# A change to a kernel

A Trainium2 kernel in raw Bass. Each change is traced through the code before it is run; then its result is given, and at the end why.

## The inputs

From the reference program:

~~~python
D_MODEL = 1024
BATCH = 1
SEQ = 512
DEPTH = 2
CHUNK = 64
N_EVEN = (DEPTH + 1) // 2
N_ODD = DEPTH // 2
GLA_HEADS = 4
GLA_DK = 64
GLA_DV = 128
GLA_GATE_RANK = 16
GLA_TAU = 16.0
SWA_Q_HEADS = 8
SWA_KV_HEADS = 2
SWA_HEAD_DIM = 64
SWA_WINDOW = 128
SWA_WINDOW_CHUNKS = SWA_WINDOW // CHUNK
ROPE_THETA = 10000.0
GDN_HEADS = 8
GDN_DK = 128
GDN_DV = 128
CONV_K = 4
CONV_CH = 2 * GDN_HEADS * GDN_DK + GDN_HEADS * GDN_DV
D_FF = ((8 * D_MODEL + 3 * 256 - 1) // (3 * 256)) * 256
ALPHA = (2 * DEPTH) ** 0.25
BETA_INIT = (8 * DEPTH) ** -0.25
LN_EPS = 1e-5
RMS_EPS = 1e-6
EVEN_WIDTHS = (GLA_HEADS * GLA_DK, GLA_HEADS * GLA_DK, GLA_HEADS * GLA_DV, GLA_GATE_RANK,
               GLA_HEADS * GLA_DV, SWA_Q_HEADS * SWA_HEAD_DIM, SWA_KV_HEADS * SWA_HEAD_DIM,
               SWA_KV_HEADS * SWA_HEAD_DIM)
EVEN_IN = sum(EVEN_WIDTHS)
EVEN_MIX = GLA_HEADS * GLA_DV + SWA_Q_HEADS * SWA_HEAD_DIM
ODD_WIDTHS = (CONV_CH, GDN_HEADS, GDN_HEADS, GDN_HEADS * GDN_DV)
def setup_inputs(seed: int = 0) -> dict:
    key = jax.random.key(seed)
    ks = jax.random.split(key, 24)
    f32 = jnp.float32
    nrm = lambda kk, shape, scale: jax.random.normal(kk, shape, f32) * scale
    dt0 = jnp.exp(jax.random.uniform(ks[10], (N_ODD, GDN_HEADS), f32, math.log(1e-3), math.log(1e-1)))
    return {
        'x': nrm(ks[0], (BATCH, SEQ, D_MODEL), 1.0),
        'ev_w_in': nrm(ks[1], (N_EVEN, D_MODEL, EVEN_IN), D_MODEL ** -0.5),
        'ev_gla_w_a2': nrm(ks[2], (N_EVEN, GLA_GATE_RANK, GLA_HEADS * GLA_DK), GLA_GATE_RANK ** -0.5),
        'ev_gla_b_a': nrm(ks[3], (N_EVEN, GLA_HEADS * GLA_DK), 0.1),
        'ev_gla_norm_g': 1.0 + nrm(ks[4], (N_EVEN, GLA_HEADS * GLA_DV), 0.02),
        'ev_swa_sinks': nrm(ks[5], (N_EVEN, SWA_Q_HEADS), 1.0),
        'ev_w_out': nrm(ks[6], (N_EVEN, EVEN_MIX, D_MODEL), BETA_INIT * EVEN_MIX ** -0.5),
        'od_w_in': nrm(ks[7], (N_ODD, D_MODEL, ODD_IN), D_MODEL ** -0.5),
        'od_conv_w': nrm(ks[8], (N_ODD, CONV_K, CONV_CH), CONV_K ** -0.5),
        'od_a_log': jnp.log(jax.random.uniform(ks[9], (N_ODD, GDN_HEADS), f32, 1.0, 16.0)),
        'od_dt_bias': dt0 + jnp.log(-jnp.expm1(-dt0)),
        'od_norm_g': 1.0 + nrm(ks[11], (N_ODD, GDN_DV), 0.02),
        'od_w_out': nrm(ks[12], (N_ODD, ODD_MIX, D_MODEL), BETA_INIT * ODD_MIX ** -0.5),
        'ffn_w_gate': nrm(ks[13], (DEPTH, D_MODEL, D_FF), D_MODEL ** -0.5),
        'ffn_w_up': nrm(ks[14], (DEPTH, D_MODEL, D_FF), D_MODEL ** -0.5),
        'ffn_w_down': nrm(ks[15], (DEPTH, D_FF, D_MODEL), BETA_INIT * D_FF ** -0.5),
        'ln1_g': 1.0 + nrm(ks[16], (DEPTH, D_MODEL), 0.02),
        'ln1_b': nrm(ks[17], (DEPTH, D_MODEL), 0.02),
        'ln2_g': 1.0 + nrm(ks[18], (DEPTH, D_MODEL), 0.02),
        'ln2_b': nrm(ks[19], (DEPTH, D_MODEL), 0.02),
    }
def setup_inputs(seed=0):
    import zlib
    import numpy as np
    out = dict(_drawn_inputs(seed))
    spreads = {}
    factors = {'ev_gla_w_a2': 3.332,
     'ev_gla_b_a': 8.0,
     'ev_gla_norm_g': 8.0,
     'ev_swa_sinks': 8.0,
     'od_norm_g': 67.017}
    for name, (base, spread) in spreads.items():
        noise = np.random.default_rng([zlib.crc32(name.encode()), seed]).standard_normal(out[name].shape)
        drawn = base * np.exp(spread * noise) if base else spread * noise
        out[name] = jnp.asarray(drawn.astype(out[name].dtype))
    for name, factor in factors.items():
        out[name] = (out[name] * factor).astype(out[name].dtype)
    return out
~~~

## The kernel

This version passes the check below. Parts that the changes do not touch are left out, as marked.

~~~python
from contextlib import ExitStack
import numpy as np
import concourse.bass as bass
from concourse import mybir
F32 = mybir.dt.float32
F32R = mybir.dt.float32r
I32 = mybir.dt.int32
ALU = mybir.AluOpType
ACT = mybir.ActivationFunctionType
AX = mybir.AxisListType.X
P = 128
D = 1024
SEQ = 512
NT = SEQ // P
KD = D // P
CH = 64
# ... lines 17 to 22 left out
GH, GDK, GDV, GRANK, TAU = 4, 64, 128, 16, 16.0
QH, KVH, HD = 8, 2, 64
RH = HD // 2
GDN_H = 8
# ... lines 27 to 41 left out
SB = 32
# ... lines 43 to 52 left out
        last = i // (2 * lv) * (2 * lv) + lv - 1
# ... lines 54 to 75 left out
        k0 = 0
# ... lines 77 to 109 left out
BLOCKS_AT, ROWS_FROM = 12, 13
CONV_ORDER = [part * KD + n for part in (1, 0, 2) for n in range(KD)]
# ... lines 112 to 114 left out
EVEN_FILLERS = [[("gr", t)] for t in range(NT)]
TAIL_FILLERS = {0: [("mix", 0, 0, 0), ("mix", 0, 0, 1)], 1: [("mix", 1, 0, 2)]}
# ... lines 117 to 122 stand in the diff
    def ln(i):
        u.extend(("xT", i, k) for k in range(KD))
# ... lines 125 to 129 left out
    u += [("sq", t) for t in tiles] + [("skv", t) for t in tiles] + [("const", 0), ("const", 1)]
    u += [("gq", 0), ("gq", 1), ("gk", 0), ("gk", 1), ("ga",)]
    for t in tiles:
        u += [("qT", t), ("kT", t)]
# ... lines 134 to 144 stand in the diff
    ln(2)
    for i, n in enumerate(CONV_ORDER):
# ... lines 147 to 174 left out
    u += [("mix", 1, half, t) for half in range(2) for t in tiles if ("mix", 1, half, t) not in FILLED]
# ... lines 176 to 178 left out
    uses, slots, turn, ring = [0] * 8, {}, 0, list(range(8))
    for key in u:
# ... lines 181 to 186 left out
        elif key == TAIL_FILLERS[1][0]:
            free = [slots[k][0] for k in (("ds", NT - 1, 64), ("oT", 1, NT - 2, 0), ("oT", 1, NT - 2, 1))]
            ring, turn = free + [b for b in ring if b not in free], 0
        if key in held:
            b = held[key]
        else:
            b = ring[turn % len(ring)]
            turn += 1
        slots[key] = (b, uses[b])
        uses[b] += 1
    return slots
def trunk_kernel(nc, A, out):
    blocks = weight_plan(A)
    NB = len(blocks)
    slot = unit_plan()
    first_block = {}
# ... lines 203 to 205 left out
    with ctx:
        base = (nc.sbuf_base + 63) // 64 * 64
        here = [base]
        def sb(name, shape, dt=F32, at=None):
            size = (int(np.prod(shape[1:])) * 4 + 31) // 32 * 32
            off = here[0] if at is None else at
            if at is None:
                here[0] += size
            assert off + size <= nc.sbuf_usable_end, (name, off + size)
            return nc.alloc_sbuf_tensor_at(name, shape, dt, offset=off)
# ... lines 216 to 218 left out
        x_hi = sb("x_hi", [P, KD, SEQ], F32R)
        x_lo = sb("x_lo", [P, KD, SEQ], F32R)
# ... lines 221 to 223 left out
        eye = sb("eye", [P, P])
# ... lines 225 to 250 left out
        oms = sb("oms", [P, GDN_H])
        ones = sb("ones", [P, 1])
# ... lines 253 to 260 stand in the diff
        g_q = sb("g_q", [P, 2, SEQ])
        g_k = sb("g_k", [P, 2, SEQ])
        g_kd = sb("g_kd", [P, 2, SEQ])
        g_B = sb("g_B", [P, 2, SEQ])
# ... lines 265 to 267 left out
        g_r = sb("g_r", [P, NT, GH * GDV])
# ... lines 269 to 278 left out
        rope = sb("rope", [P, NT, 2, RH])
        r_tmp = sb("r_tmp", [P, 4, QH, RH])
# ... lines 281 to 293 stand in the diff
        ln_rows = sb("ln_rows", [P, 2, D])
        f_ab = sb("f_ab", [P, 4, SEQ])
# ... lines 296 to 319 left out
        OO = sb("OO", [P, GDN_H, P])
# ... lines 321 to 330 left out
        t_dram = nc.dram_tensor("t_blocks", (P, SB, 2, SB), F32).ap()
# ... lines 332 to 349 left out
        def bank(key):
            return banks[slot[key][0]]
        def full(e, key):
            if e is nc.vector or e is nc.scalar:
                e.drain()
            e.wait_ge(bank_full[slot[key][0]], slot[key][1] + 1)
        def taken(e, key):
            e.wait_ge(bank_taken[slot[key][0]], slot[key][1] + 1)
        def take(ins, key):
            ins.then_inc(bank_taken[slot[key][0]], 1)
# ... lines 360 to 376 left out
        for b, (name, k0, nk, width, _) in enumerate(blocks):
            last = b + 1 == NB or blocks[b + 1][0] != name
# ... lines 379 to 393 left out
                block_end.append((bank_full[slot[key][0]], slot[key][1] + 1))
        s = {n: sem(n) for n in (
# ... lines 396 to 402 stand in the diff
            "q_decayed", "edl_ready", "kd_ready", "ov_ready", "or_ready", "o_scaled", "o_odd",
        )}
# ... lines 405 to 414 left out
        tile_cols = [slice(t * P, (t + 1) * P) for t in range(NT)]
# ... lines 416 to 418 left out
        def _(sp):
            def load_block(b):
                name, k0, nk, width, view = blocks[b]
# ... lines 422 to 424 left out
                sp.dma_start(dst, view).then_inc(w_landed[b % 2], 16)
            for k in range(KD):
                sp.dma_start(x_fm[:, k, :], A["x_fm"][k * P:(k + 1) * P, :]).then_inc(x_fm_landed[k], 16)
# ... lines 428 to 442 left out
            for dst, src in small:
                sp.dma_start(dst, src).then_inc(consts, 16)
            sp.wait_ge(s["a2_cleared"], 1)
            for q in range(P // SB):
                sp.dma_start(g_a2[q * SB:q * SB + GRANK, :], A["ev_gla_w_a2"][0]).then_inc(consts, 16)
# ... lines 448 to 460 left out
            at = [2]
            load_until(first_block[("gk",)])
            low_part_there(sp, 0, KD - 2)
# ... lines 464 to 470 stand in the diff
            load_ln(2)
            def load_rows(t):
                if t == 0:
                    sp.wait_ge(s["dec_rows_out"], 32)
                    sp.wait_ge(s["arg32"], 2)
                else:
                    sp.wait_ge(s["e_ready"], 2 * t)
                    sp.wait_ge(s["gt_arg"], 2 * t)
# ... lines 479 to 484 left out
            sp.wait_ge(s["t_blk_ready"], 1)
            sp.dma_start(t_dram[:, :, 1, :], t_blkT).then_inc(s["t_blk_out"], 16)
            sp.wait_ge(s["t_blk_ready"], 2)
            sp.dma_start(t_dram[:, :, 0, :], t_blk).then_inc(s["t_blk_out"], 16)
            sp.wait_ge(s["t_blk_out"], 32)
            def load_blocks(t):
                if t:
                    load_rows(t)
                    sp.wait_ge(s["blocks_spread"], t)
                    full(sp, ("ds", t - 1, 32))
                for q in range(P // SB):
                    src = t_dram[q * SB + t * GDN_H:q * SB + (t + 1) * GDN_H, :, :, :].rearrange("h i a c -> i h a c")
# ... lines 497 to 516 left out
        def _(pool):
            def split_lo(b):
                for i, c in enumerate(pieces(b)):
                    pool.wait_ge(w_hi_ready, split_count(b, i))
                    pool.tensor_tensor(w_lo[:, b % 2, c], w_raw[:, b % 2, c], w_hi[:, b % 2, c].bitcast(F32),
                                       ALU.subtract).then_inc(w_lo_ready, 1)
# ... lines 523 to 557 left out
            def delta_rule():
                pool.wait_ge(consts, 16 * (N_CONST + N_CONST_ODD))
                pool.wait_ge(s["x_affine"], 4 * NT)
                for t in range(NT):
# ... lines 562 to 584 left out
                    for name in (("og", 1), ("mix", 1, 0)):
                        if t == SPLIT_IN[name]:
# ... lines 587 to 593 stand in the diff
                    for t in range(NT):
# ... lines 595 to 600 stand in the diff
                    full(pool, ("xT", i, KD - 1))
# ... lines 602 to 610 left out
        def _(act):
            steps = [0]
            split = [0]
            def link(ins):
                steps[0] += 1
                ins.then_inc(s["act_step"], 1)
                act.wait_ge(s["act_step"], steps[0])
            def split_to(b):
                while split[0] <= min(b, NB - 1):
                    i = split[0]
                    act.wait_ge(w_landed[i % 2], 16 * (i // 2 + i % 2))
                    if i >= 2:
                        act.wait_ge(*block_end[i - 2])
                        low_weights_all(act, i - 2)
                    for c in pieces(i):
                        act.activation(w_hi[:, i % 2, c], w_raw[:, i % 2, c], ACT.Copy).then_inc(w_hi_ready, 1)
                    split[0] += 1
            def round_x(i):
                gcol = 32 * ((i + 1) % 2) + 8 * ((i - 1) // 2)
                for k in range(0, KD, 2):
                    full(act, ("xT", i, k))
                    src = bank(("xT", i, k))[:, :]
                    g, v = lnc[:, gcol + k:gcol + k + 1], lnc[:, gcol + 16 + k:gcol + 17 + k]
                    act.activation(x_hi[:, k, :], src, ACT.Identity, scale=g, bias=v).then_inc(s["x_hi_ready"], 1)
# ... lines 635 to 638 left out
                    act.activation(x_hi[:, k + 1, :], f_ab[:, (k + 1) % 4, :], ACT.Copy).then_inc(s["x_hi_ready"], 1)
            def layer_norm(i):
                for t in range(NT):
                    act.wait_ge(s["ln_var"], NT * (i - 1) + t + 1)
                    act.activation(rstd[:, t:t + 1], mv[:, t, 1:2], ACT.Sqrt, bias=eps[:, 0:1])\
# ... lines 644 to 651 stand in the diff
                    b = first_block[("gate", layer, f)]
                    split_to(b + 1)
# ... lines 654 to 660 left out
                    for j in range(2):
                        taken(act, ("up", layer, f + j))
                        act.activation(h_hi[:, f + j, :], f_ab[:, 2 + j, :], ACT.Copy).then_inc(s["h_hi_ready"], 1)
                    split_to(b + 3)
            def fm4(key):
                return bank(key)[:, :].rearrange("p (k n) -> p k n", k=4)
# ... lines 667 to 671 left out
            def round_first(k):
                act.wait_ge(x_fm_landed[k], 16)
                act.activation(x_hi[:, k, :], x_fm[:, k, :], ACT.Copy).then_inc(s["x_hi_ready"], 1)
            for kk, c in enumerate(pieces(0)):
                act.wait_ge(w_first[kk], 16)
                act.activation(w_hi[:, 0, c], w_raw[:, 0, c], ACT.Copy).then_inc(s["w_first_hi"], 1)
# ... lines 678 to 690 left out
            act.dma_start(s_vsh[CH:P, :, :], s_v[0:CH, :, :]).then_inc(s["sv_shifted"], 16)
            act.dma_start(s_vsh[0:CH, 1:NT, :], s_v[CH:P, 0:NT - 1, :]).then_inc(s["sv_shifted"], 16)
# ... lines 693 to 702 left out
            split_to(first_block[("gv",)] + 1)
            for t in range(NT):
# ... lines 705 to 749 stand in the diff
            split_to(first_block[("gate", 0, 0)])
# ... lines 751 to 766 left out
            for i, n in enumerate(CONV_ORDER):
                split_to(first_block[("conv", n - n % 2)] + 1)
                full(act, ("conv", n))
                act.activation(conv_acc(i), bank(("conv", n))[:, :], ACT.Copy,
                               scale=convw[:, 9 * KD + n:9 * KD + n + 1]).then_inc(s["conv_raw"], 1)
# ... lines 772 to 888 left out
        def _(dve):
            steps = [0]
            def link(ins):
                steps[0] += 1
                ins.then_inc(s["dve_step"], 1)
                dve.wait_ge(s["dve_step"], steps[0])
            def k4(key):
                return bank(key)[:, :].rearrange("p (k n) -> p k n", k=4)
            def across(col, n):
                return col.unsqueeze(2).broadcast_to([col.shape[0], col.shape[1], n])
            def over_heads(mat, heads):
                return mat.unsqueeze(1).broadcast_to([mat.shape[0], heads, mat.shape[1]])
            def round_x(i):
# ... lines 902 to 907 left out
                for k in range(1, KD, 2):
# ... lines 909 to 911 left out
                    src = bank(("xT", i, k))[:, :]
# ... lines 913 to 918 left out
            def round_o(layer, t):
# ... lines 920 to 927 stand in the diff
                    link(dve.reciprocal(rstd[:, t:t + 1], rstd[:, t:t + 1]))
                    if i == 4:
                        dve.wait_ge(s["ln_landed"], 32 * 4)
                        for h in range(2):
                            c = slice(h * 512, (h + 1) * 512)
                            dve.scalar_tensor_tensor(x_tm[:, t, c], x_tm[:, t, c], mv[:, t, 0:1], ln_rows[:, 0, c],
                                                     ALU.subtract, ALU.mult).then_inc(y_ready[t], 1)
                        for h in range(2):
                            c = slice(h * 512, (h + 1) * 512)
                            dve.wait_ge(y_ready[t], h + 1)
                            dve.scalar_tensor_tensor(x_tm[:, t, c], x_tm[:, t, c], rstd[:, t:t + 1], ln_rows[:, 1, c],
                                                     ALU.mult, ALU.add).then_inc(y_half[t][h], 1)
                        return
                    for h in range(2):
                        c = slice(h * 512, (h + 1) * 512)
                        dve.tensor_scalar(x_tm[:, t, c], x_tm[:, t, c], mv[:, t, 0:1], rstd[:, t:t + 1],
                                          ALU.subtract, ALU.mult).then_inc(s["z_norm"], 1)
# ... lines 945 to 958 left out
            def add_sublayer(i, group, layer, half, t):
# ... lines 960 to 965 left out
                cols = x_tm[:, t, half * 512:(half + 1) * 512]
                take(dve.scalar_tensor_tensor(cols, cols, ALPHA, bank(key)[:, :], ALU.mult, ALU.add), key)
                taken(dve, key)
                dve.bn_stats(stats[:, t, half, :], cols).then_inc(s["half_stats"], 1)
# ... lines 970 to 981 left out
            for k in range(KD):
                if k < 4:
                    c = pieces(0)[k]
                    dve.wait_ge(s["w_first_hi"], k + 1)
                    dve.tensor_tensor(w_lo[:, 0, c], w_raw[:, 0, c], w_hi[:, 0, c].bitcast(F32), ALU.subtract)\
                       .then_inc(s["w_first_lo"], 1)
# ... lines 988 to 994 stand in the diff
                cos = over_heads(rope[:, t, 0, :], heads)
                sin = over_heads(rope[:, t, 1, :], heads)
                a, b, c, d = (r_tmp[:, i, 0:heads, :] for i in range(4))
                dve.tensor_tensor(a, src[:, :, 0:RH], cos, ALU.mult)
                dve.tensor_tensor(b, src[:, :, RH:HD], sin, ALU.mult)
                dve.tensor_tensor(c, src[:, :, RH:HD], cos, ALU.mult)
                link(dve.tensor_tensor(d, src[:, :, 0:RH], sin, ALU.mult))
                dve.tensor_tensor(dst[:, :, 0:RH], a, b, ALU.subtract)
                return dve.tensor_tensor(dst[:, :, RH:HD], c, d, ALU.add)
            for t in range(NT):
                full(dve, ("sq", t))
                dst = q_rot[:, t, :].rearrange("p (h d) -> p h d", h=QH)
                take(rotate(bank(("sq", t))[:, :].rearrange("p (h d) -> p h d", h=QH), dst, t, QH), ("sq", t))
# ... lines 1008 to 1019 stand in the diff
            for n in range(2):
# ... lines 1021 to 1030 left out
                   .then_inc(s["g_scan"], 1)
            dve.wait_ge(s["g_scan"], 2)
# ... lines 1033 to 1039 stand in the diff
            taken(dve, ("gq", 1))
            for e in range(2):
                rows = slice(e * GDK, (e + 1) * GDK)
                dve.tensor_tensor(q_pad[rows, e:GH:2, :], g_q[rows, :, :], g_e[rows, :, :], ALU.mult)\
# ... lines 1044 to 1052 stand in the diff
                for g in range(KVH):
                    key = ("score", t, g)
                    hs = slice(4 * g, 4 * g + 4)
                    full(dve, key)
                    if t == 0:
                        link(dve.memset(k4(key)[0:CH, :, 0:CH], NEG))
# ... lines 1059 to 1065 stand in the diff
                full(dve, ("gattn", t))
                take(dve.copy_predicated(g_at[:, :, :], over_heads(upto[:, :].bitcast(I32), GH),
# ... lines 1068 to 1071 left out
                for c in range(2):
# ... lines 1073 to 1075 left out
                    for h in range(GH):
                        rows = slice((h % 2) * GDK, (h % 2 + 1) * GDK)
                        col = (2 * t + c + 1) * CH - 1
                        ins = dve.scalar_tensor_tensor(
                            g_S[rows, (v + 1) % 2, h // 2, :], g_S[rows, v % 2, h // 2, :],
                            g_e[rows, h // 2, col:col + 1], bank(key)[rows, h * GDV:(h + 1) * GDV],
                            ALU.mult, ALU.add)
                    take(ins, key)
                    taken(dve, key)
# ... lines 1085 to 1116 stand in the diff
            for key in LAST_FILLERS[0]:
                add_sublayer(1, *key)
# ... lines 1119 to 1347 left out
        def _(pe):
            def fill(key):
                b, nth = slot[key]
                if nth:
                    pe.wait_ge(bank_taken[b], nth)
                return bank(key)
            def done(ins, key):
                ins.then_inc(bank_full[slot[key][0]], 1)
# ... lines 1356 to 1407 left out
            def tm_group(name, wait_k, src=xcols, kt=KD, in_turn=False, tiles=range(NT), pair_last=False):
# ... lines 1409 to 1433 left out
                for t, bb in [(0, b), (1, b), (0, b + 1), (1, b + 1)] + [(t, bb) for t in range(2, NT) for bb in (b, b + 1)]:
                    _, k0, nk, width, _v = blocks[bb]
                    for kk in range(nk):
                        if t == 0:
                            weights_there(bb, kk)
                            wait_k(k0 + kk)
# ... lines 1440 to 1444 left out
                pass
            def tile_of(key, k0=0, k1=KD):
# ... lines 1447 to 1453 stand in the diff
                    ins = mm3(ps[:, :], xcols(k, tile_cols[key[-1]]), weights(b + k // 4, k % 4, 0, 512),
                              k == 0, k == KD - 1)
                if key[0] == "mix" and key[-1] == NT - 1 and k1 == 4:
                    ins.then_inc(w_used, 1)
                if k1 == KD:
                    done(ins, key)
# ... lines 1460 to 1462 left out
            def turn_x(i):
                for t in range(NT):
                    for k in range(KD):
                        if k % 4 == 0:
                            pe.wait_ge(s["z_norm"], 2 * (NT * (i - 1) + t) + k // 4 + 1)
                        ps = fill(("xT", i, k)) if t == 0 else bank(("xT", i, k))
                        ins = pe.transpose(ps[:, tile_cols[t]], x_tm[:, t, k * P:(k + 1) * P], eye[:, :])
# ... lines 1470 to 1479 stand in the diff
                    for j in range(4):
                        k = 4 * i + j
                        src = o_tm[:, t % 2, k * P:(k + 1) * P] if layer == 0 else OO[:, k, :]
                        ins = pe.transpose(ps[:, j * P:(j + 1) * P], src, eye[:, :])
# ... lines 1484 to 1490 stand in the diff
                for f in range(0, KF, 2):
# ... lines 1492 to 1513 left out
            for t in range(NT):
                ps = fill(("qT", t))
                taken(pe, ("sq", t))
                for j in range(4):
                    ins = pe.transpose(ps[:, j * P:(j + 1) * P], q_rot[:, t, j * P:(j + 1) * P], eye[:, :])
# ... lines 1519 to 1526 stand in the diff
                ps = fill(("a2", n))
                done(pe.matmul(ps[:, :], g_a2[:, n * P:(n + 1) * P], g_ga[:, :], start=True, stop=True), ("a2", n))
            tm_group(("gv",), no_wait)
            pe.wait_ge(s["k_gated"], 1)
            pe.wait_ge(s["k_decayed"], 1)
            pe.wait_ge(s["q_gated"], 2)
# ... lines 1533 to 1535 left out
            def across_chunks(t, c, ps, start):
                rows = slice(c * CH, (c + 1) * CH)
                cols = slice(t * P + c * CH, t * P + (c + 1) * CH)
                for h in range(GH):
                    pe.matmul(ps[rows, h * GDV:(h + 1) * GDV], q_pad[:, h, cols], g_S[:, c, h // 2, :],
                              start=h == 0, stop=False, skip_group_check=True)
            def chunk_state(t, c):
                rows = slice(c * CH, (c + 1) * CH)
                ps = fill(("gstate", t, c))
                for h in range(GH):
                    dims = slice(h % 2 * GDK, (h % 2 + 1) * GDK)
# ... lines 1547 to 1552 stand in the diff
                    for hh in range(4):
# ... lines 1554 to 1570 stand in the diff
                        cols = slice(t * P + c * CH, t * P + (c + 1) * CH)
# ... lines 1572 to 1579 left out
                if t:
# ... lines 1581 to 1588 stand in the diff
                for h in range(GH):
                    for c in range(2):
                        rows = slice(c * CH, (c + 1) * CH)
# ... lines 1592 to 1622 stand in the diff
                    tile_of(key, k0, k0 + 4)
# ... lines 1624 to 1812 left out
~~~

## The check

Each version is built for the chip and then run in the instruction-level simulator with its race detector on. The run must end, and the outputs must be finite and agree with the reference within bounds. A version can fail by a data race, a semaphore race, a deadlock, NaN or inf, wrong values, a read of memory that it has not written, or a refusal by the build. The simulator fills memory that was never written with NaN and refuses most reads of bytes that still belong to an earlier tile.

## Change 1, to the kernel above

~~~diff
--- before.py
+++ after.py
@@ -117,6 +117,8 @@
 LAST_FILLERS = {0: [("mix", 0, 0, 2)], 1: []}
 FILLED = set(FILLERS.values()) | set(TAIL_FILLERS[0] + TAIL_FILLERS[1] + LAST_FILLERS[0])
 OG_ORDER = [FILLERS[k] for k in sorted(FILLERS) if FILLERS[k][0] == "og"]
+def turned(layer, t, i):
+    return ("sout", t) if (layer, i) == (0, 1) else ("oT", layer, t, i)
 def unit_plan():
     u = []
     tiles = range(NT)
@@ -134,11 +136,11 @@
     u += [("a2", 0), ("a2", 1)] + [("gv", t) for t in tiles]
     for t in tiles:
         u += [("score", t, 0), ("score", t, 1), ("kd", t)] + EVEN_FILLERS[t]
-        u += [("gattn", t), ("gstate", t, 0), ("gout", t), ("gstate", t, 1), ("probT", t, 0), ("probT", t, 1)]
         if t:
-            u += [("oT", 0, t - 1, 0), ("oT", 0, t - 1, 1)]
-        u += [("sout", t)]
-    u += TAIL_FILLERS[0] + [("oT", 0, NT - 1, 0), ("oT", 0, NT - 1, 1)] + LAST_FILLERS[0]
+            u += [("probT", t - 1, 0), ("probT", t - 1, 1), ("oT", 0, t - 1, 0), ("sout", t - 1)]
+        u += [("gattn", t), ("gstate", t, 0), ("gout", t), ("gstate", t, 1)]
+    u += TAIL_FILLERS[0] + [("probT", NT - 1, 0), ("probT", NT - 1, 1), ("sout", NT - 1), ("oT", 0, NT - 1, 0)]
+    u += LAST_FILLERS[0]
     u += [("mix", 0, half, t) for half in range(2) for t in tiles if ("mix", 0, half, t) not in FILLED]
     ln(1)
     ffn(0)
@@ -253,8 +255,7 @@
         eps = sb("eps", [P, 2])
         s_max = sb("s_max", [P, QH])
         s_snk = sb("s_snk", [P, QH])
-        s_den = sb("s_den", [P, QH])
-        g_mu = sb("g_mu", [P, GH])
+        s_den = sb("s_den", [P, 2, QH])
         g_var = sb("g_var", [P, GH])
         ARENA = here[0]
         q_pad = sb("q_pad", [P, GH, SEQ])
@@ -281,13 +282,15 @@
         s_v = sb("s_v", [P, NT, KVH * HD])
         s_vsh = sb("s_vsh", [P, NT, KVH * HD])
         s_qT = sb("s_qT", [P, QH // 2, SEQ])
-        s_kT = sb("s_kT", [P, 2 * KVH, CH + SEQ])
+        s_kT = sb("s_kT", [P, KVH, CH + SEQ])
         q_rot_at = here[0]
         q_rot = sb("q_rot", [P, NT, QH * HD])
-        k_pad = sb("k_pad", [P, NT, 2 * KVH, P])
-        s_p = sb("s_p", [P, 2, 512], at=q_rot_at)
-        s_pT = sb("s_pT", [P, 2, 512], at=q_rot_at + 4096)
-        o_tm = sb("o_tm", [P, 2, D], at=q_rot_at + 8192)
+        k_twice = sb("k_twice", [P, NT, KVH, P])
+        s_p = sb("s_p", [P, 2, KVH, 512], at=q_rot_at)
+        s_pT = sb("s_pT", [P, KVH, 512], at=q_rot_at + 8192)
+        o_tm = sb("o_tm", [P, 2, GH * GDV])
+        g_st = sb("g_st", [P, GH, 6])
+        g_mv = sb("g_mv", [P, GH, 2])
         here[0] = ARENA
         h_hi = sb("h_hi", [P, KF, SEQ], F32R)
         h_lo = sb("h_lo", [P, KF, SEQ], F32R)
@@ -396,7 +399,7 @@
             "eye_landed", "x_landed", "ln_landed", "warm_ready", "w_first_hi", "w_first_lo", "x_hi_ready", "x_lo_even", "x_lo_odd", "z_norm", "half_stats", "ln_stat", "ln_var",
             "x_affine", "out_sent", "act_step", "dve_step", "o_hi_ready", "h_hi_ready", "h_lo_ready",
             "sv_copied", "sv_shifted", "k_rotated", "a2_exp", "a2_mid", "a2_cleared", "g_scan", "g_exp", "g_gate",
-            "k_decayed", "q_gated", "k_gated", "s_shift", "s_prob", "o_var", "o_rstd", "o_even", "gr_ready",
+            "k_decayed", "q_gated", "k_gated", "s_shift", "s_prob", "s_den_ready", "s_weight", "o_var", "o_rstd", "o_even", "gr_ready",
             "ba_landed", "ba_exp", "ba_mid", "g_ready", "dec_ready", "dec_exp", "conv_raw", "conv_silu",
             "dec32", "arg32", "exp32", "a32_ready", "a32_out", "a_blk_in", "a_blk_ready", "ssq_ready", "rk2_ready", "rn_ready", "t_blk_ready", "t_blk_out",
             "blocks_landed", "blocks_spread", "dec_rows_ready", "dec_rows_out", "rows_landed", "e_ready", "gt_arg", "gt_exp", "gate_ready", "o_sq",
@@ -464,7 +467,7 @@
             low_part_there(sp, 0, KD - 1)
             sp.dma_start(x_tm[:, :, :], A["x"][0].rearrange("(t p) d -> p t d", p=P)).then_inc(s["x_landed"], 16)
             load_until(first_block[("gate", 0, 0)] + 1)
-            taken(sp, ("oT", 0, NT - 1, 1))
+            taken(sp, turned(0, NT - 1, 1))
             load_ln(1)
             load_until(first_block[("down", 0, 1)])
             sp.wait_ge(s["x_affine"], 2 * NT)
@@ -587,7 +590,7 @@
                             split_lo(first_block[name])
                             split_lo(first_block[name] + 1)
             for b in range(2, NB):
-                if first_block[("og", 1)] <= b < first_block[("mix", 1, 1)]:
+                if first_block[("og", 1)] <= b < first_block[("mix", 1, 1)] or b == first_block[("mix", 0, 0)]:
                     continue
                 split_lo(b)
                 if b == first_block[("gr",)] + 1:
@@ -595,6 +598,13 @@
                         taken(pool, ("gr", t))
                         pool.tensor_tensor(g_r[:, t, :], g_r[:, t, :], g_norm[:, :], ALU.mult)\
                             .then_inc(s["gr_ready"], 1)
+                        if t == NT - 1:
+                            split_lo(b + 1)
+                        pool.wait_ge(s["s_den_ready"], t + 1)
+                        for g in range(KVH):
+                            p = s_p[:, t % 2, g, :].rearrange("p (h n) -> p h n", h=4)
+                            den = s_den[:, t % 2, 4 * g:4 * g + 4].unsqueeze(2).broadcast_to([P, 4, P])
+                            pool.tensor_tensor(p, p, den, ALU.mult).then_inc(s["s_weight"], 1)
                 if b in affine:
                     i, t = affine[b]
                     n = 2 * (NT * (i - 1) + t)
@@ -644,8 +654,8 @@
                        .then_inc(s["ln_stat"], 1)
             def round_o(layer, t):
                 for i in range(2):
-                    full(act, ("oT", layer, t, i))
-                    act.activation(x_hi[:, 4 * i:4 * i + 4, tile_cols[t]], fm4(("oT", layer, t, i)),
+                    full(act, turned(layer, t, i))
+                    act.activation(x_hi[:, 4 * i:4 * i + 4, tile_cols[t]], fm4(turned(layer, t, i)),
                                    ACT.Copy).then_inc(s["o_hi_ready"], 1)
             def ffn(layer):
                 for f in range(0, KF, 2):
@@ -705,45 +715,47 @@
                 full(act, ("qT", t))
                 take(act.activation(s_qT[:, :, tile_cols[t]], fm4(("qT", t)), ACT.Copy), ("qT", t))
                 full(act, ("kT", t))
-                take(act.activation(s_kT[:, :, CH + t * P:CH + (t + 1) * P], fm4(("kT", t)), ACT.Copy), ("kT", t))
+                take(act.activation(s_kT[:, :, CH + t * P:CH + (t + 1) * P],
+                                    bank(("kT", t))[:, 0:KVH * P].rearrange("p (g n) -> p g n", g=KVH), ACT.Copy), ("kT", t))
             act.wait_ge(s["a2_mid"], 2)
             link(act.activation(g_e[:, :, :], g_kd[:, :, :], ACT.Exp))
             act.activation(g_e[:, :, :], g_e[:, :, :], ACT.Ln, bias=1.0).then_inc(s["a2_exp"], 1)
             act.wait_ge(s["g_scan"], 2)
             act.activation(g_e[:, :, :], g_B[:, :, :], ACT.Exp, scale=1.0 / TAU).then_inc(s["g_exp"], 1)
             act.wait_ge(s["g_gate"], 1)
-            act.activation(s_p[:, :, :], s_p[:, :, :], ACT.Exp, scale=1.0 / TAU).then_inc(s["g_exp"], 1)
+            act.activation(s_p[:, 0, :, :], s_p[:, 0, :, :], ACT.Exp, scale=1.0 / TAU).then_inc(s["g_exp"], 1)
             act.wait_ge(s["k_decayed"], 1)
-            act.activation(s_p[:, :, :], g_B[:, :, :], ACT.Exp, scale=-1.0 / TAU).then_inc(s["g_exp"], 1)
+            act.activation(s_p[:, 0, :, :], g_B[:, :, :], ACT.Exp, scale=-1.0 / TAU).then_inc(s["g_exp"], 1)
             split_to(first_block[("gr",)])
             for t in range(NT):
                 full(act, ("gv", t))
                 take(act.activation(g_v[:, t, :], bank(("gv", t))[:, :], ACT.Copy), ("gv", t))
             split_to(first_block[("gr",)] + 1)
+            def copy_probs(t):
+                for g in range(KVH):
+                    full(act, ("probT", t, g))
+                    take(act.activation(s_pT[:, g, :], bank(("probT", t, g))[:, :], ACT.Copy), ("probT", t, g))
             for t in range(NT):
                 full(act, ("kd", t))
                 take(act.activation(g_kdt[:, :, :], bank(("kd", t))[:, 0:2 * P].rearrange("p (k n) -> p k n", k=2),
                                     ACT.Copy), ("kd", t))
+                if t:
+                    copy_probs(t - 1)
                 for g in range(KVH):
                     act.wait_ge(s["s_shift"], KVH * t + g + 1)
                     act.activation(s_snk[:, 4 * g:4 * g + 4], s_snk[:, 4 * g:4 * g + 4], ACT.Exp)
-                    act.activation(s_p[:, g, :], s_p[:, g, :], ACT.Exp).then_inc(s["s_prob"], 1)
+                    act.activation(s_p[:, t % 2, g, :], s_p[:, t % 2, g, :], ACT.Exp).then_inc(s["s_prob"], 1)
+                if t:
+                    round_o(0, t - 1)
                 for key in EVEN_FILLERS[t]:
                     if key[0] == "gr":
                         full(act, key)
                         take(act.activation(g_r[:, key[1], :], bank(key)[:, :], ACT.Silu), key)
                 if t == NT - 1:
-                    split_to(first_block[("mix", 0, 0)])
-                for g in range(KVH):
-                    full(act, ("probT", t, g))
-                    take(act.activation(s_pT[:, g, :], bank(("probT", t, g))[:, :], ACT.Copy), ("probT", t, g))
-                if t == NT - 1:
                     split_to(first_block[("mix", 0, 0)] + 1)
                 act.wait_ge(s["o_var"], t + 1)
-                act.activation(g_var[:, :], g_var[:, :], ACT.Sqrt, scale=1.0 / GDV, bias=eps[:, 0:1])\
-                   .then_inc(s["o_rstd"], 1)
-                if t:
-                    round_o(0, t - 1)
+                act.activation(g_var[:, :], g_mv[:, :, 1], ACT.Sqrt, bias=eps[:, 0:1]).then_inc(s["o_rstd"], 1)
+            copy_probs(NT - 1)
             round_o(0, NT - 1)
             split_to(first_block[("mix", 0, 1)])
             full(act, ("mix", 0, 0, NT - 1))
@@ -920,8 +932,8 @@
                 for i in range(2):
                     dve.wait_ge(s["o_hi_ready"], 2 * (NT * layer + t) + i + 1)
                     cols = x_hi[:, 4 * i:4 * i + 4, tile_cols[t]].bitcast(F32)
-                    take(dve.tensor_tensor(x_lo[:, 4 * i:4 * i + 4, tile_cols[t]], k4(("oT", layer, t, i)), cols,
-                                           ALU.subtract), ("oT", layer, t, i))
+                    take(dve.tensor_tensor(x_lo[:, 4 * i:4 * i + 4, tile_cols[t]], k4(turned(layer, t, i)), cols,
+                                           ALU.subtract), turned(layer, t, i))
             def layer_norm(i, group, layer):
                 def normalise(t):
                     dve.wait_ge(s["ln_stat"], NT * (i - 1) + t + 1)
@@ -988,7 +1000,6 @@
                 dve.wait_ge(s["x_hi_ready"], k + 1)
                 dve.tensor_tensor(x_lo[:, k, :], x_fm[:, k, :], x_hi[:, k, :].bitcast(F32), ALU.subtract)\
                    .then_inc(s[("x_lo_even", "x_lo_odd")[k % 2]], 1)
-            link(dve.memset(k_pad[:, :, :, :].rearrange("p a b c -> p (a b c)"), 0.0))
             dve.wait_ge(zeroed, 8)
             dve.wait_ge(consts, 16 * N_CONST)
             def rotate(src, dst, t, heads):
@@ -1008,12 +1019,11 @@
             taken(dve, ("sq", NT - 1))
             for t in range(NT):
                 dve.wait_ge(s["sv_copied"], t + 1)
-                even = k_pad[:, t, :, :].rearrange("p (g e) c -> p g e c", e=2)
                 src = bank(("skv", t))[:, 0:KVH * HD].rearrange("p (h d) -> p h d", h=KVH)
-                last = rotate(src, even[:, :, 0, 0:HD], t, KVH)
+                last = rotate(src, k_twice[:, t, :, 0:HD], t, KVH)
                 take(last, ("skv", t))
                 taken(dve, ("skv", t))
-                dve.tensor_copy(even[:, :, 1, HD:P], even[:, :, 0, 0:HD]).then_inc(s["k_rotated"], 1)
+                dve.tensor_copy(k_twice[:, t, :, HD:P], k_twice[:, t, :, 0:HD]).then_inc(s["k_rotated"], 1)
             for i, (dst, n) in enumerate(((lnc, 66), (convw, 96))):
                 full(dve, ("const", i))
                 take(dve.tensor_copy(dst[:, 0:n], bank(("const", i))[:, 0:n]), ("const", i))
@@ -1033,7 +1043,7 @@
             full(dve, ("kT", NT - 1))
             for n in range(2):
                 bv = g_B[:, n, :].rearrange("p (c l) -> p c l", l=CH)
-                ins = dve.tensor_tensor(s_p[:, n, :].rearrange("p (c l) -> p c l", l=CH),
+                ins = dve.tensor_tensor(s_p[:, 0, n, :].rearrange("p (c l) -> p c l", l=CH),
                                         bv[:, :, CH - 1:CH].broadcast_to([P, NC, CH]), bv, ALU.subtract)
             ins.then_inc(s["g_gate"], 1)
             dve.wait_ge(s["g_exp"], 1)
@@ -1044,9 +1054,9 @@
                    .then_inc(s["q_gated"], 1)
             dve.wait_ge(s["g_exp"], 2)
             taken(dve, ("gk", 1))
-            dve.tensor_tensor(g_kd[:, :, :], g_k[:, :, :], s_p[:, :, :], ALU.mult).then_inc(s["k_decayed"], 1)
+            dve.tensor_tensor(g_kd[:, :, :], g_k[:, :, :], s_p[:, 0, :, :], ALU.mult).then_inc(s["k_decayed"], 1)
             dve.wait_ge(s["g_exp"], 3)
-            dve.tensor_tensor(g_k[:, :, :], g_k[:, :, :], s_p[:, :, :], ALU.mult).then_inc(s["k_gated"], 1)
+            dve.tensor_tensor(g_k[:, :, :], g_k[:, :, :], s_p[:, 0, :, :], ALU.mult).then_inc(s["k_gated"], 1)
             def heads4(ap):
                 return ap.rearrange("p (h n) -> p h n", h=4)
             for t in range(NT):
@@ -1059,7 +1069,9 @@
                     link(dve.tensor_reduce(s_max[:, hs], k4(key), AX, ALU.max))
                     link(dve.scalar_tensor_tensor(s_max[:, hs], s_max[:, hs], HD ** -0.5, sinks[:, hs],
                                                   ALU.mult, ALU.max))
-                    take(dve.scalar_tensor_tensor(heads4(s_p[:, g, :]), k4(key), HD ** -0.5,
+                    if t >= 2:
+                        full(dve, ("probT", t - 2, g))
+                    take(dve.scalar_tensor_tensor(heads4(s_p[:, t % 2, g, :]), k4(key), HD ** -0.5,
                                                   across(s_max[:, hs], P), ALU.mult, ALU.subtract), key)
                     dve.tensor_tensor(s_snk[:, hs], sinks[:, hs], s_max[:, hs], ALU.subtract)\
                        .then_inc(s["s_shift"], 1)
@@ -1085,32 +1097,30 @@
                 for g in range(KVH):
                     hs = slice(4 * g, 4 * g + 4)
                     dve.wait_ge(s["s_prob"], KVH * t + g + 1)
-                    link(dve.tensor_reduce(s_den[:, hs], heads4(s_p[:, g, :]), AX, ALU.add))
-                link(dve.tensor_tensor(s_den[:, :], s_den[:, :], s_snk[:, :], ALU.add))
-                link(dve.reciprocal(s_den[:, :], s_den[:, :]))
+                    link(dve.tensor_reduce(s_den[:, t % 2, hs], heads4(s_p[:, t % 2, g, :]), AX, ALU.add))
+                den = s_den[:, t % 2, :]
+                link(dve.tensor_tensor(den, den, s_snk[:, :], ALU.add))
+                dve.reciprocal(den, den).then_inc(s["s_den_ready"], 1)
                 key = ("gout", t)
                 full(dve, key)
-                og = heads4(o_tm[:, t % 2, 0:512])
-                link(dve.tensor_reduce(g_mu[:, :], k4(key), AX, ALU.add))
-                link(dve.tensor_scalar(g_mu[:, :], g_mu[:, :], 1.0 / GDV, None, ALU.mult))
-                take(dve.tensor_tensor(og, k4(key), across(g_mu[:, :], GDV), ALU.subtract), key)
-                taken(dve, key)
-                sq = r_tmp[:, 0:2, :, :].rearrange("p a b c -> p (a b c)")
-                link(dve.tensor_tensor(sq, o_tm[:, t % 2, 0:512], o_tm[:, t % 2, 0:512], ALU.mult))
-                dve.tensor_reduce(g_var[:, :], heads4(sq), AX, ALU.add).then_inc(s["o_var"], 1)
+                for h in range(GH):
+                    ins = dve.bn_stats(g_st[:, h, :], k4(key)[:, h, :])
+                link(ins)
+                for h in range(GH):
+                    ins = dve.bn_aggr(g_mv[:, h, :], g_st[:, h, :])
+                ins.then_inc(s["o_var"], 1)
+                if t:
+                    round_o(0, t - 1)
                 dve.wait_ge(s["o_rstd"], t + 1)
                 link(dve.reciprocal(g_var[:, :], g_var[:, :]))
-                link(dve.tensor_tensor(og, og, across(g_var[:, :], GDV), ALU.mult))
+                for h in range(GH):
+                    ins = dve.tensor_scalar(o_tm[:, t % 2, h * GDV:(h + 1) * GDV], k4(key)[:, h, :], g_mv[:, h, 0:1],
+                                            g_var[:, h:h + 1], ALU.subtract, ALU.mult)
+                take(ins, key)
+                taken(dve, key)
                 dve.wait_ge(s["gr_ready"], t + 1)
-                dve.tensor_tensor(o_tm[:, t % 2, 0:512], o_tm[:, t % 2, 0:512], g_r[:, t, :], ALU.mult)\
+                dve.tensor_tensor(o_tm[:, t % 2, :], o_tm[:, t % 2, :], g_r[:, t, :], ALU.mult)\
                    .then_inc(s["o_even"], 1)
-                key = ("sout", t)
-                full(dve, key)
-                take(dve.tensor_tensor(o_tm[:, t % 2, 512:D].rearrange("p (h n) -> p h n", h=QH),
-                                       bank(key)[:, :].rearrange("p (h n) -> p h n", h=QH),
-                                       across(s_den[:, :], HD), ALU.mult), key)
-                if t:
-                    round_o(0, t - 1)
             for key in TAIL_FILLERS[0]:
                 add_sublayer(1, *key)
             round_o(0, NT - 1)
@@ -1447,7 +1457,7 @@
                 b = first_block[key[:-1]]
                 if key[0] == "mix" and k0 == 0:
                     for i in range(2):
-                        taken(pe, ("oT", key[1], key[-1], i))
+                        taken(pe, turned(key[1], key[-1], i))
                 ps = fill(key) if k0 == 0 else bank(key)
                 for k in range(k0, k1):
                     weights_there(b + k // 4, k % 4)
@@ -1470,10 +1480,9 @@
                         if t == NT - 1:
                             done(ins, ("xT", i, k))
             def turn_o(layer, t):
-                for i in range(2):
+                for i in range(2 if layer else 1):
                     if layer == 0:
                         pe.wait_ge(s["o_even"], t + 1)
-                        taken(pe, ("sout", t))
                     else:
                         pe.wait_ge(s["o_odd"], 2 * t + i + 1)
                     ps = fill(("oT", layer, t, i))
@@ -1484,7 +1493,7 @@
                     done(ins, ("oT", layer, t, i))
             def mix_and_norm(layer):
                 def have(k):
-                    taken(pe, ("oT", layer, NT - 1, k // 4))
+                    taken(pe, turned(layer, NT - 1, k // 4))
                 tm_group(("mix", layer, 1), have, in_turn=True)
                 turn_x(2 * layer + 1)
             def ffn(layer):
@@ -1519,8 +1528,8 @@
                 done(ins, ("qT", t))
                 ps = fill(("kT", t))
                 pe.wait_ge(s["k_rotated"], t + 1)
-                for j in range(4):
-                    ins = pe.transpose(ps[:, j * P:(j + 1) * P], k_pad[:, t, j, :], eye[:, :])
+                for g in range(KVH):
+                    ins = pe.transpose(ps[:, g * P:(g + 1) * P], k_twice[:, t, g, :], eye[:, :])
                 done(ins, ("kT", t))
             taken(pe, ("ga",))
             for n in range(2):
@@ -1547,6 +1556,23 @@
                     ins = pe.matmul(ps[dims, h * GDV:(h + 1) * GDV], g_kdt[rows, h // 2, dims],
                                     g_v[rows, t, h * GDV:(h + 1) * GDV], start=True, stop=True)
                 done(ins, ("gstate", t, c))
+            def turn_probs(t):
+                for g in range(KVH):
+                    pe.wait_ge(s["s_weight"], KVH * t + g + 1)
+                    ps = fill(("probT", t, g))
+                    for j in range(4):
+                        ins = pe.transpose(ps[:, j * P:(j + 1) * P], s_p[:, t % 2, g, j * P:(j + 1) * P], eye[:, :])
+                    done(ins, ("probT", t, g))
+            def windowed(t):
+                out = fill(("sout", t))[:, :].rearrange("p (k c n) -> p k c n", k=4, c=2)
+                for g in range(KVH):
+                    taken(pe, ("probT", t, g))
+                    probs = s_pT[:, g, :].rearrange("p (k e c n) -> p k e c n", k=2, e=2, c=2)
+                    for c, vals in enumerate((s_vsh, s_v)):
+                        for e in range(2):
+                            ins = pe.matmul(out[e * HD:(e + 1) * HD, 2 * g:2 * g + 2, c, :],
+                                            vals[:, t, g * HD:(g + 1) * HD], probs[:, :, e, c, :], start=True, stop=True)
+                done(ins, ("sout", t))
             for t in range(NT):
                 for g in range(KVH):
                     ps = fill(("score", t, g))
@@ -1554,17 +1580,24 @@
                         h = 4 * g + hh
                         for c in range(2):
                             chunk = 2 * t + c
+                            dims = slice(h % 2 * HD, (h % 2 + 1) * HD)
                             ins = pe.matmul(ps[c * CH:(c + 1) * CH, hh * P:(hh + 1) * P],
-                                            s_qT[:, h // 2, chunk * CH:(chunk + 1) * CH],
-                                            s_kT[:, 2 * g + h % 2, chunk * CH:chunk * CH + 2 * CH],
+                                            s_qT[dims, h // 2, chunk * CH:(chunk + 1) * CH],
+                                            s_kT[dims, g, chunk * CH:chunk * CH + 2 * CH],
                                             start=True, stop=True)
                     done(ins, ("score", t, g))
                 ps = fill(("kd", t))
                 for n in range(2):
                     ins = pe.transpose(ps[:, n * P:(n + 1) * P], g_kd[:, n, tile_cols[t]], eye[:, :])
                 done(ins, ("kd", t))
-                for key in EVEN_FILLERS[t]:
-                    tile_of(key, 0, 6)
+                gr = ("gr", t)
+                tile_of(gr, 0, 3)
+                if t:
+                    turn_probs(t - 1)
+                    turn_o(0, t - 1)
+                tile_of(gr, 3, 6)
+                if t:
+                    windowed(t - 1)
                 ps = fill(("gattn", t))
                 for h in range(GH):
                     for c in range(2):
@@ -1581,8 +1614,7 @@
                     taken(pe, ("gstate", t - 1, 1))
                 across_chunks(t, 0, go, True)
                 chunk_state(t, 1)
-                for key in EVEN_FILLERS[t]:
-                    tile_of(key, 6, 8 if t else 7)
+                tile_of(gr, 6, 8)
                 taken(pe, ("gstate", t, 0))
                 across_chunks(t, 1, go, True)
                 taken(pe, ("gattn", t))
@@ -1592,31 +1624,14 @@
                         ins = pe.matmul(go[rows, h * GDV:(h + 1) * GDV], g_at[rows, h, :], g_v[rows, t, h * GDV:(h + 1) * GDV],
                                         start=False, stop=h == GH - 1, skip_group_check=True)
                 done(ins, ("gout", t))
-                for g in range(KVH):
-                    pe.wait_ge(s["s_prob"], KVH * t + g + 1)
-                    ps = fill(("probT", t, g))
-                    for j in range(4):
-                        ins = pe.transpose(ps[:, j * P:(j + 1) * P], s_p[:, g, j * P:(j + 1) * P], eye[:, :])
-                    done(ins, ("probT", t, g))
-                if t:
-                    turn_o(0, t - 1)
-                else:
-                    tile_of(EVEN_FILLERS[0][0], 7, 8)
-                ps = fill(("sout", t))
-                for g in range(KVH):
-                    taken(pe, ("probT", t, g))
-                    for hh in range(4):
-                        h = 4 * g + hh
-                        for c in range(2):
-                            vals = s_vsh if c == 0 else s_v
-                            ins = pe.matmul(ps[c * CH:(c + 1) * CH, h * HD:(h + 1) * HD],
-                                            s_pT[:, g, hh * P + c * CH:hh * P + (c + 1) * CH],
-                                            vals[:, t, g * HD:(g + 1) * HD], start=True, stop=True)
-                done(ins, ("sout", t))
             last = ("mix", 0, 0, NT - 1)
-            for k0 in (0, 4):
-                for key in TAIL_FILLERS[0]:
-                    tile_of(key, k0, k0 + 4)
+            for key in TAIL_FILLERS[0]:
+                tile_of(key, 0, 4)
+            turn_probs(NT - 1)
+            tile_of(TAIL_FILLERS[0][0], 4, 6)
+            windowed(NT - 1)
+            tile_of(TAIL_FILLERS[0][0], 6, 8)
+            tile_of(TAIL_FILLERS[0][1], 4, 8)
             turn_o(0, NT - 1)
             for k0 in (0, 4):
                 for key in LAST_FILLERS[0] + [last]:
~~~

### Trace

1. The diff, in order:
- `turned` names the tile holding half i; for (0, 1) it is `("sout", t)`. `unit_plan` reorders the even units: each t ≥ 1 now has `probT`, `oT` and `sout` of t-1 between `gr` and `gattn`.
- SBUF: `s_den` [P,2,QH]; `g_mu` gone; `s_kT` two planes; `k_twice` for `k_pad`; `s_p` [P,2,KVH,512]; `s_pT` at q_rot_at + 8192; `o_tm`, `g_st`, `g_mv` get their own space.
- Semaphores `s_den_ready`, `s_weight` are added.
- SP waits on `turned(0, NT-1, 1)` before `load_ln(1)`.
- Pool skips block `mix 0 0` at its own turn in the block loop, having split it at t = NT-1 of the `gr` loop, and multiplies `s_p` by `s_den`.
- ACT: `copy_probs(t-1)` and `round_o(0, t-1)` move; the Sqrt reads `g_mv`.
- DVE: `k_twice`, a `probT` wait, bn_stats/bn_aggr, `round_o` moved.
- PE: `turn_probs`, `windowed`, sliced score operands, `gr` in pieces 0..3, 3..6, 6..8, and a new tail.

2. Space. `q_rot` takes 4·512·4 = 8192 bytes and `k_twice` 4·2·128·4 = 4096. `s_p` is 8192 bytes over `q_rot`; `s_pT` is 4096 bytes over exactly `k_twice`. `o_tm` is 4096, `g_st` 96, `g_mv` 32. This stretch totals 16512 bytes against 16384, while `s_kT` falls from 9216 to 4608. The space shrinks.

3. Is `s_p` written while `q_rot` is still read? `full(dve, ("kT", NT - 1))` precedes the first write. PE issues `qT` before `kT`, and its matmuls complete in program order. The same wait covers `k_twice` before `s_pT`.

4. Do the sliced scores read the right rows? `k_twice` carries the key head in columns 0..63 and 64..127, so its transpose has the head on both partition halves. `s_kT[dims, g, ...]` and `s_qT[dims, h // 2, ...]` share `dims`, 0..63 for even h and 64..127 for odd h. Both operands start on the same partition, and the contraction of 64 gives the earlier sum without the padding zeros.

5. `windowed` writes `out[e*HD:(e+1)*HD, 2g:2g+2, c, :]`. For head h = 4g + 2k + e this is row e·64 + d of group 2g + k, the row that transposing column h·64 + d of the old `o_tm` half would give. Output columns split as k=4, c=2, n=64, which fills 512. `probs[:, :, e, c, :]` has 2 by 64 columns. The layout agrees.

6. Pool's multiply: `s_den_ready` ≥ t+1 follows the reciprocal and all of DVE's reductions of `s_p`, and those reductions waited for `s_prob`. The operands are SBUF, legal for GpSimd. PE waits for `s_weight` ≥ KVH·t+g+1. Reuse of half t % 2 waits for `probT` of t-2, and that full means its transposes have read `s_p`. `s_den[:, t % 2]` is rewritten at t+2 after that same wait, which implies Pool is past it.

7. SP's wait: does `sout` 3 taken cover the reading of `o_tm`? DVE's `round_o` handles i=0 first, behind `o_hi_ready` ≥ 7, and ACT raised that only after `oT` 3 0 was full. The take of `sout` 3 comes later in the same queue, so the wait covers it.

8. Bank plan. A ring of eight is in `ring = list(range(8))`, with `b = ring[turn % len(ring)]`. Counting from `score 0 0` as 0 (the true offset only renames banks):
- t=0: score 0, 1; kd 2; gr 3; gattn 4; gstate0 5; gout 6; gstate1 7.
- t=1: score 8, 9; kd 10; gr 11; probT 12, 13; oT 14; sout 15; gattn 16; gstate0 17; gout 18; gstate1 19.
- t=3: score 32, 33; kd 34; gr 35; probT 36, 37; oT 38; sout 39; gattn 40; gstate0 41; gout 42; gstate1 43.

Each position modulo 8 is a bank. PE's printed fills follow this order.

9. Can each t=1 fill get its bank? `probT` 12 reuses gattn 0 (bank 4), taken by DVE. `oT` 14 reuses gout 0 (bank 6), taken at t=0 after `o_rstd`. `sout` 15 reuses gstate1 0 (bank 7), taken. `gattn` 16 reuses score 8, which DVE takes without needing later PE work. `gout` 18 reuses kd 10, taken by ACT at the top of its iteration. `gstate1` 19 reuses position 11, which is `("gr", 1)` on bank 3.

10. Is `gr` 1 taken by then? PE's printed order in iteration t is `tile_of(gr, 0, 3)`, probabilities, `tile_of(gr, 3, 6)`, `windowed`, gattn, `across_chunks(t, 0, go, True)`, `chunk_state(t, 1)`, and only then `tile_of(gr, 6, 8)`. `chunk_state` begins with `ps = fill(("gstate", t, c))`, and `fill` does `pe.wait_ge(bank_taken[b], nth)` with nth counting every earlier use of bank 3, `gr` 1 included. `tile_of` calls `done` only `if k1 == KD`, hence in the 6..8 piece. ACT takes `gr` behind `full(act, key)`. PE therefore waits for ACT's take, ACT waits for PE's done, and that done sits behind PE's own wait. No other engine gives that increment: each tile is taken once.

11. Was this closed before? Formerly `gstate1` stood four places after `gr`. Position +8 was the second `oT` at t ≥ 1, and the next `score` at t=0; both are filled after `gr` ended. At t=0 the new plan also gives distance 4, so iteration 0 runs. The four units moved in front create the distance of 8 from t=1 on.

12. Could left-out lines change this? Lines 181 to 186 are not shown, nor what `held` contains. A ring shorter than eight would not help: with 4 to 7 banks the unit that meets `gr`'s bank is `probT`, `oT`, `sout`, `gattn`, `gstate0` or `gout`, all also filled before `gr` ends. A held bank for these keys would, and no printed line shows one.

13. The tail: `mix 0 0 0` 44 and `mix 0 0 1` 45 stay open over `probT` 46, 47 and `sout` 48, none eight places away. It adds no cycle, but is never reached.

14. Weighing: layouts, aliasing and the Pool handshake close in steps 3 to 7. The cycle in step 10 does not depend on timing; PE would stop in iteration t=1 at the fill of `("gstate", 1, 1)`, with ACT behind it at `full(("gr", 1))`. The forecast is a deadlock, the remaining doubt being the unseen `held` lines.

Verdict before the run: it deadlocks (chance of passing: 8 in 100).

### Result

The version failed with a data race.

~~~text
PsumBankConflict: PSUM bank conflict (core 0): PE WRITE(bank5) and the earlier PE WRITE(bank5) both use PSUM bank 5, partitions 0-31, and nothing orders them: the earlier instruction is PE instruction #445 and engine PE is only synchronized with PE instructions through #348. PSUM collision: two Tensor Engine matmuls from different row tiles (stationary operands at SBUF partitions 0 and 64, tiling mode 64x64) write the same PSUM bank quadrant (partitions 0-63 and 0-63) without ordering. The PE array runs different row tiles of one tiling mode concurrently; on trn2 this is NRT error 1004 (PSUM_COLLISION) at 4 or more fp32 columns per matmul and silently wrong sums at 1-2 columns.
Prior Instruction I-4820 :  PE Matmult wait:S[bank_taken5]>=3 out=[dt.float32@bank5_set:[[512, 64], [1, 128]]] in=[dt.float32@s_kT_111_set:[[1152, 64], [1, 128]], dt.float32@s_qT_110_set:[[2048, 64], [1, 64]]] start_tensor_calc=True stop_tensor_calc=True tile_size=(64, 64) tile_position=(0, 0) 
Current Instruction I-4822 :  PE Matmult out=[dt.float32@bank5_set+128:[[512, 64], [1, 128]]] in=[dt.float32@s_kT_111_set+73728:[[1152, 64], [1, 128]], dt.float32@s_qT_110_set+131072:[[2048, 64], [1, 64]]] start_tensor_calc=True stop_tensor_calc=True tile_size=(64, 64) tile_position=(64, 0) 
~~~

## Trying a fix

Both writes are scores. I-4820 reads `s_qT` and `s_kT` at partition 0, tile_position (0, 0); I-4822 reads both 64 partitions on, (64, 0), and writes 128 columns further in bank5, partitions 0-63. Adding `dims` to the operands made this: hh = 0 and 1 of one g alternate row tiles inside one `("score", t, g)` bank. Queue order does not separate row tiles. A repair can be a wait, an explicit drain or one row tile per bank. Giving bank g the heads 2·hh + g keeps the sliced contraction without a wait; sinks and `windowed` must follow that head order, the other softmax operands stay slot-indexed. Step 10's cycle, likely still there because `held` is unseen, is mended too by finishing `gr` before `chunk_state(t, 1)`.

~~~diff
--- before.py
+++ after.py
@@ -1068,5 +1068,5 @@
                         link(dve.memset(k4(key)[0:CH, :, 0:CH], NEG))
                     link(dve.tensor_reduce(s_max[:, hs], k4(key), AX, ALU.max))
-                    link(dve.scalar_tensor_tensor(s_max[:, hs], s_max[:, hs], HD ** -0.5, sinks[:, hs],
+                    link(dve.scalar_tensor_tensor(s_max[:, hs], s_max[:, hs], HD ** -0.5, sinks[:, g:QH:2],
                                                   ALU.mult, ALU.max))
                     if t >= 2:
@@ -1074,5 +1074,5 @@
                     take(dve.scalar_tensor_tensor(heads4(s_p[:, t % 2, g, :]), k4(key), HD ** -0.5,
                                                   across(s_max[:, hs], P), ALU.mult, ALU.subtract), key)
-                    dve.tensor_tensor(s_snk[:, hs], sinks[:, hs], s_max[:, hs], ALU.subtract)\
+                    dve.tensor_tensor(s_snk[:, hs], sinks[:, g:QH:2], s_max[:, hs], ALU.subtract)\
                        .then_inc(s["s_shift"], 1)
                 full(dve, ("gattn", t))
@@ -1566,11 +1566,12 @@
             def windowed(t):
                 out = fill(("sout", t))[:, :].rearrange("p (k c n) -> p k c n", k=4, c=2)
-                for g in range(KVH):
-                    taken(pe, ("probT", t, g))
-                    probs = s_pT[:, g, :].rearrange("p (k e c n) -> p k e c n", k=2, e=2, c=2)
-                    for c, vals in enumerate((s_vsh, s_v)):
-                        for e in range(2):
+                for e in range(2):
+                    taken(pe, ("probT", t, e))
+                    probs = s_pT[:, e, :].rearrange("p (k c n) -> p k c n", k=4, c=2)
+                    for g in range(KVH):
+                        for c, vals in enumerate((s_vsh, s_v)):
                             ins = pe.matmul(out[e * HD:(e + 1) * HD, 2 * g:2 * g + 2, c, :],
-                                            vals[:, t, g * HD:(g + 1) * HD], probs[:, :, e, c, :], start=True, stop=True)
+                                            vals[:, t, g * HD:(g + 1) * HD], probs[:, 2 * g:2 * g + 2, c, :],
+                                            start=True, stop=True)
                 done(ins, ("sout", t))
             for t in range(NT):
@@ -1578,5 +1579,5 @@
                     ps = fill(("score", t, g))
                     for hh in range(4):
-                        h = 4 * g + hh
+                        h = 2 * hh + g
                         for c in range(2):
                             chunk = 2 * t + c
@@ -1584,5 +1585,5 @@
                             ins = pe.matmul(ps[c * CH:(c + 1) * CH, hh * P:(hh + 1) * P],
                                             s_qT[dims, h // 2, chunk * CH:(chunk + 1) * CH],
-                                            s_kT[dims, g, chunk * CH:chunk * CH + 2 * CH],
+                                            s_kT[dims, h // 4, chunk * CH:chunk * CH + 2 * CH],
                                             start=True, stop=True)
                     done(ins, ("score", t, g))
@@ -1614,6 +1615,6 @@
                     taken(pe, ("gstate", t - 1, 1))
                 across_chunks(t, 0, go, True)
+                tile_of(gr, 6, 8)
                 chunk_state(t, 1)
-                tile_of(gr, 6, 8)
                 taken(pe, ("gstate", t, 0))
                 across_chunks(t, 1, go, True)
~~~

Each score bank now sees one row tile, and its two column tiles write different quadrants. Slot hh of bank e is head 2·hh + e; `windowed` takes slots 2g and 2g + 1, so heads 4g + e and 4g + 2 + e land in groups 2g and 2g + 1 as before. Space and counts stay. With `gr` done first, ACT can take it before the `gstate` fill. The risk is the bank plan of the left-out later units and hidden zeroing of `s_kT`; a pass is more likely than not. Chance of passing: 69 in 100.

The patched version passed the check.

The run confirms that the regrouped scores pass the race detector and keep the values; on a chip the patched version was not run. The patch cures the fault and keeps the sliced contraction. The move of `tile_of(gr, 6, 8)` was not run alone, and whether it was needed rests on the left-out `held` lines, as the try said. It gives up `gr` work as filler behind `chunk_state(t, 1)`, whose fill now follows directly on the end of `gr`.

## Why change 1 failed

The deciding rule is in the Trainium skill's PSUM page and in the message: TensorE writes from different row tiles of one tiling mode must not meet unordered in one bank and quadrant. Disjoint columns do not help. Before the change the contraction ran over all 128 partitions, with the zeros of `k_pad`, so there was a single row tile.

A chip would be harmed: that page measured error 1004 at four or more fp32 columns per matmul, and these write 128.

The trace in hindsight. Step 4 went wrong. It worked out that `dims` is "0..63 for even h and 64..127 for odd h", then asked only whether the two operands start on the same partition and whether the sum is unchanged. It left out where the two row tiles write. Step 3's reliance on program order holds for its own purpose, but that order does not protect different row tiles in one bank.

The cycle of steps 8 to 10 recounts correctly on the printed ring of eight. It is likely a real second fault, but no run showed it: the scores of t = 0 come earlier, and the patched version also finishes `gr` before `chunk_state(t, 1)`. Step 14 wrongly took the layouts as closed by steps 3 to 7, although step 4 had left the output banks of the two row tiles unchecked.

Step 12 has a small slip: counted from `gr`, a ring of 4 to 7 banks meets `sout`, `gattn`, `gstate0` or `gout` at t ≥ 1, while `probT` and `oT` stand only one to three places on. Its conclusion for those iterations is unaffected.

To carry over. When a change slices a matmul's contraction so that stationary operands start at different partitions, check for every pair of row tiles of one tiling mode that they write different PSUM banks or quadrants, or that a wait or an explicit drain orders the two writes; disjoint columns are not enough.
